# A change to a kernel

A Trainium2 kernel in Tile for eight cores. Each change is traced through the code before it is run; then its result is given, and at the end why.

## The inputs

From the reference program:

~~~python
D_MODEL = 1024
BATCH = 1
SEQ = 1024
DEPTH = 1
CHUNK = 64
QBLK = 128
N_MIXERS = 4
N_MEM = 256
ATT_HEADS = 16
ATT_HD = D_MODEL // ATT_HEADS
ML_HEADS = 4
ML_DK = D_MODEL // 2 // ML_HEADS
ML_DV = D_MODEL // ML_HEADS
GLA_HEADS = 4
GLA_DK = D_MODEL // 2 // GLA_HEADS
GLA_DV = D_MODEL // GLA_HEADS
GLA_RANK = 16
GLA_TAU = 16.0
XA_HEADS = 4
XA_HD = D_MODEL // XA_HEADS
D_FF = 2816
CONV_W = 3
DN_ALPHA = (2.0 * DEPTH) ** 0.25
DN_BETA = (8.0 * DEPTH) ** -0.25
LN_EPS = 1e-5
RMS_EPS = 1e-6
FOX_F_BIAS = 2.0
ML_F_BIAS = 3.0
SB_IN = 3 * D_MODEL
FOX_IN = 3 * D_MODEL + ATT_HEADS
ML_WIDTHS = [ML_HEADS * ML_DK, ML_HEADS * ML_DK, ML_HEADS * ML_DV, ML_HEADS * ML_DV, ML_HEADS, ML_HEADS]
GLA_WIDTHS = [GLA_HEADS * GLA_DK, GLA_HEADS * GLA_DK, GLA_HEADS * GLA_DV, GLA_HEADS * GLA_DV, GLA_RANK]
kernel_name = 'hybrid_sb_fox_mlstm_gla_trunk'
F32 = jnp.float32
_drawn_inputs = setup_float32
def setup_float32(seed: int = 0) -> dict:
    key = jax.random.key(0)
    ks = iter(jax.random.split(key, 32))
    D = D_MODEL
    n_occ = [len(range(m, DEPTH, N_MIXERS)) for m in range(N_MIXERS)]
    nrm = lambda shape, s: jax.random.normal(next(ks), shape, F32) * s
    return {
        'x': jax.random.normal(next(ks), (BATCH, SEQ, D), F32),
        'mem': jax.random.normal(next(ks), (BATCH, N_MEM, D), F32),
        'ln_g': 1.0 + nrm((DEPTH, 3, D), 0.02),
        'ln_b': nrm((DEPTH, 3, D), 0.02),
        'mix_wo': _dense(next(ks), (DEPTH, D, D), D, DN_BETA),
        'sb_win': _dense(next(ks), (n_occ[0], D, SB_IN), D),
        'fox_win': _dense(next(ks), (n_occ[1], D, FOX_IN), D),
        'fox_bf': FOX_F_BIAS + nrm((n_occ[1], ATT_HEADS), 0.1),
        'ml_win': _dense(next(ks), (n_occ[2], D, sum(ML_WIDTHS)), D),
        'ml_bi': nrm((n_occ[2], ML_HEADS), 0.1),
        'ml_bf': ML_F_BIAS + nrm((n_occ[2], ML_HEADS), 0.1),
        'gla_win': _dense(next(ks), (n_occ[3], D, sum(GLA_WIDTHS)), D),
        'gla_wa2': _dense(next(ks), (n_occ[3], GLA_RANK, GLA_HEADS * GLA_DK), GLA_RANK),
        'gla_ba': nrm((n_occ[3], GLA_HEADS * GLA_DK), 0.1),
        'gla_norm_g': 1.0 + nrm((n_occ[3], GLA_DV), 0.02),
        'xa_wq': _dense(next(ks), (DEPTH, D, D), D),
        'xa_wkv': _dense(next(ks), (DEPTH, D, 2 * D), D),
        'xa_wo': _dense(next(ks), (DEPTH, D, D), D, DN_BETA),
        'ffn_up': _dense(next(ks), (DEPTH, D, 2 * D_FF), D),
        'ffn_conv': _dense(next(ks), (DEPTH, CONV_W, 1, 2 * D_FF), CONV_W),
        'ffn_conv_b': nrm((DEPTH, 2 * D_FF), 0.02),
        'ffn_down': _dense(next(ks), (DEPTH, D_FF, D), D_FF, DN_BETA),
    }
def setup_float32(seed=0):
    import zlib
    import numpy as np
    out = dict(_drawn_inputs(seed))
    spreads = {}
    factors = {'ffn_conv_b': 6.444}
    for name, (base, spread) in spreads.items():
        noise = np.random.default_rng([zlib.crc32(name.encode()), seed]).standard_normal(out[name].shape)
        drawn = base * np.exp(spread * noise) if base else spread * noise
        out[name] = __import__('jax').numpy.asarray(drawn.astype(out[name].dtype))
    for name, factor in factors.items():
        out[name] = (out[name] * factor).astype(out[name].dtype)
    return out
def setup_inputs():
    return {k: jnp.asarray(v).astype(jnp.bfloat16) for k, v in setup_float32(0).items()}
~~~

## The kernel

This version passes the check below.

~~~python
import numpy as np
import concourse.bass as bass
from concourse import mybir
from concourse.libnrt import PhysicalAddress, get_dma_mask_from_physical, logical_to_physical_core_id
from concourse.replica_groups import ReplicaGroups
AF = mybir.ActivationFunctionType
ALU = mybir.AluOpType
BF = mybir.dt.bfloat16
F32 = mybir.dt.float32
AX = mybir.AxisListType
ET = mybir.EngineType
ALPHA = 2.0 ** 0.25
LN_EPS = 1e-5
NEG = -30000.0
G8 = [list(range(8))]
def input_shard_spec():
    return {"ffn_down": (None, "hbm", None)}
def _targets(arm):
    me = arm.logical % 8
    base = arm.logical - me
    phys = lambda r: logical_to_physical_core_id(base + r, arm.node_id_4, trn_type="TRN2")
    return me, phys
def _xfer(arm_phys, dst_phys, engines, sem, src, dst):
    pa = PhysicalAddress.from_phys(dst_phys)
    return bass.RemoteDMATransfer(
        dma_engine_mask=engines, srcs=[src],
        dsts=[bass.Dst(dst, rid=pa.rid, pnc=pa.pnc, write_sem=sem.sem)],
        alu_op=bass.HOSTGEN_ALU_COPY)
def _pick(ps, pd, taken, n):
    free = get_dma_mask_from_physical(ps, pd) & ~taken
    mine = [e for e in range(16) if free >> e & 1][:n]
    assert len(mine) == n, (ps, pd, hex(free))
    return sum(1 << e for e in mine)
def kernel(tc, ins, outs):
    nc = tc.nc
    out = outs[0][0]
    x_in = ins["x"][0]
    pid = nc.sync.partition_id()
    pid_all = nc.partition_id()
    par = nc.sync.snap(pid % 2)
    c128 = nc.sync.snap(pid * 128)
    f1408 = nc.sync.snap(par * 1408)
    f11 = nc.sync.snap(par * 11)
    import contextlib
    with tc.sbuf_pool(name="cst", bufs=1) as cst, tc.sbuf_pool(name="wts", bufs=1) as wts, \
         tc.sbuf_pool(name="glo", bufs=1) as glo, tc.sbuf_pool(name="rot", bufs=3) as rot, \
         tc.psum_pool(name="pmm", bufs=6) as pmm, tc.psum_pool(name="po", bufs=2) as po:
        phase_a = contextlib.ExitStack()
        act = phase_a.enter_context(tc.sbuf_pool(name="pha", bufs=1))
        ident = cst.tile([128, 128], BF, name="ident")
        nc.gpsimd.memset(ident[:], 0.0)
        nc.gpsimd.affine_select(out=ident[:], in_=ident[:], compare_op=ALU.not_equal, fill=1.0,
                                base=0, pattern=[[-1, 128]], channel_multiplier=1)
        mstrict = cst.tile([128, 128], BF, name="mstrict")
        nc.gpsimd.memset(mstrict[:], 1.0)
        nc.gpsimd.affine_select(out=mstrict[:], in_=mstrict[:], compare_op=ALU.is_gt, fill=0.0,
                                base=0, pattern=[[1, 128]], channel_multiplier=-1)
        tri = cst.tile([128, 128], BF, name="tri")
        nc.gpsimd.memset(tri[:], -1.0)
        nc.gpsimd.affine_select(out=tri[:], in_=tri[:], compare_op=ALU.is_ge, fill=0.0,
                                base=0, pattern=[[-1, 128]], channel_multiplier=1)
        ones = cst.tile([128, 128], BF, name="ones")
        nc.vector.memset(ones[:], -1.0)
        zero = cst.tile([128, 512], BF, name="zero")
        nc.vector.memset(zero[:], 0.0)
        a_hi = float(np.float32(ALPHA).astype(mybir.dt.np(BF)) if hasattr(mybir.dt, "np") else 1.1875)
        a_lo = ALPHA - a_hi
        dhi = cst.tile([128, 128], BF, name="dhi")
        dlo = cst.tile([128, 128], BF, name="dlo")
        nc.vector.tensor_scalar(out=dhi[:], in0=ident[:], scalar1=a_hi, scalar2=None, op0=ALU.mult)
        nc.vector.tensor_scalar(out=dlo[:], in0=ident[:], scalar1=a_lo, scalar2=None, op0=ALU.mult)
        arow = cst.tile([2, 128], BF, name="arow")
        nc.vector.memset(arow[:], a_lo)
        nc.vector.memset(arow[0:1, :], a_hi)
        mhalf = cst.tile([128, 1], F32, name="mhalf")
        nc.vector.memset(mhalf[:], -0.5)
        win = ins["sb_win"][0].rearrange("(k p) n -> p k n", p=128)
        wqkv = act.tile([128, 3, 8, 128], BF, name="wqkv")
        xn = []
        for i in range(8):
            t = act.tile([128, 1024], BF, name=f"xn{i}", tag="xn", bufs=4)
            xn.append(t)
        def ldx(i):
            nc.sync.dma_start(out=xn[i][:], in_=x_in[i * 128:(i + 1) * 128, :])
        def ldw(j):
            nc.sync.dma_start(out=wqkv[:, j], in_=win[:, :, bass.ds(c128 + j * 1024, 128)])
        with tc.manual_schedule(engines={ET.SP, ET.Activation}):
            for i in (1, 3):
                nc.scalar.dma_start(out=xn[i][:], in_=x_in[i * 128:(i + 1) * 128, :])
            ldx(0); ldx(2); ldw(0); ldw(1)
            for i in range(4, 8):
                ldx(i)
            ldw(2)
            memn = act.tile([128, 2, 1024], BF, name="memn")
            nc.sync.dma_start(out=memn[:], in_=ins["mem"][0].rearrange("(m p) d -> p m d", p=128))
            wkvr = ins["xa_wkv"][0].rearrange("(k p) n -> p k n", p=128)
            wkv = act.tile([128, 2, 8, 128], BF, name="wkv")
            for j in range(2):
                nc.sync.dma_start(out=wkv[:, j], in_=wkvr[:, :, bass.ds(c128 + j * 1024, 128)])
            xown = glo.tile([128, 1024], BF, name="xown")
            nc.sync.dma_start(out=xown[:], in_=x_in[bass.ds(c128, 128), :])
            rowsA = cst.tile([48, 128], BF, name="rowsA")
            rowsB = cst.tile([88, 128], BF, name="rowsB")
            cw = ins["ffn_conv"][0].rearrange("j o (t p) -> (j o) t p", p=128)
            cb = ins["ffn_conv_b"][0].rearrange("(t p) -> t p", p=128)
            small = [(rowsA[0:24, :], lambda: ins["ln_g"][0].rearrange("l (k p) -> (l k) p", p=128)),
                     (rowsA[24:48, :], lambda: ins["ln_b"][0].rearrange("l (k p) -> (l k) p", p=128))]
            brow = cst.tile([2, 1024], BF, name="brow")
            small.append((brow[:], lambda: ins["ln_b"][0, 0:1, :].broadcast_to([2, 1024])))
            for gv in range(2):
                for j in range(4):
                    r = (gv * 4 + j) * 11
                    off = bass.ds(f11 + gv * 22, 11)
                    small.append((rowsB[r:r + 11, :],
                                  (lambda j=j, off=off: cw[j, off, :]) if j < 3 else (lambda off=off: cb[off, :])))
            wo = wts.tile([128, 8, 1024], BF, name="wo", tag="wo")
            wq = wts.tile([128, 8, 1024], BF, name="wq")
            xwo = wts.tile([128, 8, 1024], BF, name="xwo")
            for t, nm in ((wo, "mix_wo"), (wq, "xa_wq"), (xwo, "xa_wo")):
                src = ins[nm][0].rearrange("(k p) n -> p k n", p=128)
                for q in range(4):
                    nc.sync.dma_start(out=t[:, 2 * q:2 * q + 2], in_=src[:, 2 * q:2 * q + 2])
                    if small:
                        dst, src_ = small.pop(0)
                        nc.sync.dma_start(out=dst, in_=src_())
            wup = wts.tile([128, 8, 2816], BF, name="wup")
            wupr = ins["ffn_up"][0].rearrange("(k p) n -> p k n", p=128)
            def ld_wup(i):
                k, gv = i // 2, i % 2
                nc.sync.dma_start(out=wup[:, k, gv * 1408:(gv + 1) * 1408],
                                  in_=wupr[:, k, bass.ds(f1408 + gv * 2816, 1408)])
            N_EARLY = 4
            for i in range(N_EARLY):
                ld_wup(i)
        xT = act.tile([128, 8, 1024], BF, name="xT", tag="big")
        qT = act.tile([128, 1024], BF, name="qT")
        kT = act.tile([128, 1024], BF, name="kT")
        v = act.tile([128, 8, 128], BF, name="v")
        def transpose_x(i, split, pool=None):
            sl = slice(i * 128, (i + 1) * 128)
            for hf in range(2):
                ks = slice(4 * hf, 4 * hf + 4)
                pt = (pool or pmm).tile([128, 4, 128], BF, name="pt", tag="o" if pool else "mm")
                for k in range(4):
                    nc.tensor.transpose(pt[:, k, :], xn[i][:, (4 * hf + k) * 128:(4 * hf + k + 1) * 128], ident[:])
                if split and hf:
                    nc.scalar.activation(xT[:, ks, sl], pt[:], AF.Copy)
                else:
                    nc.vector.tensor_copy(xT[:, ks, sl], pt[:])
        def qk(j, c, on_act=False):
            sl = slice(c * 512, (c + 1) * 512)
            p = po.tile([128, 512], F32, name="pq", tag="o")
            for k in range(8):
                nc.tensor.matmul(p[:], wqkv[:, j, k, :], xT[:, k, sl], start=(k == 0), stop=(k == 7))
            if on_act:
                nc.scalar.activation((qT, kT)[j][:, sl], p[:], AF.Copy, scale=(0.125, 1.0)[j])
            elif j == 0:
                nc.vector.tensor_scalar(out=qT[:, sl], in0=p[:], scalar1=0.125, scalar2=None, op0=ALU.mult)
            else:
                nc.vector.tensor_copy(kT[:, sl], p[:])
        def vproj(c, tbs):
            p = po.tile([128, 2, 128], F32, name="pv", tag="o")
            for i, tb in enumerate(tbs):
                for k in range(8):
                    nc.tensor.matmul(p[:, i, :], xT[:, k, (4 * c + tb) * 128:(4 * c + tb + 1) * 128], wqkv[:, 2, k, :],
                                     start=(k == 0), stop=(k == 7))
            nc.vector.tensor_copy(v[:, 4 * c + tbs[0]:4 * c + tbs[1] + 1, :], p[:])
        units = {}
        for c in range(2):
            for sb in range(4 * c + 4):
                t0 = max(c * 512, sb * 128)
                units[(c, sb)] = (t0, (c + 1) * 512 - t0)
        sp = {}
        for h in range(2):
            for (c, sb), (t0, w) in units.items():
                sp[h, c, sb] = act.tile([128, w], BF, name=f"sp{h}_{c}_{sb}")
        def zmm(p, h, sb, t0, w, start, stop):
            hs = slice(64 * h, 64 * h + 64)
            nc.tensor.matmul(p[:, 0:w], kT[hs, sb * 128:(sb + 1) * 128], qT[hs, t0:t0 + w],
                             start=start, stop=stop)
        def pass1(c, sbs):
            for sb in sbs:
                t0, w = units[c, sb]
                ps = []
                for h in range(2):
                    p = pmm.tile([128, 512], F32, name="pz", tag="mm")
                    zmm(p, h, sb, t0, w, True, True)
                    ps.append(p)
                for h in range(2):
                    nc.scalar.activation(sp[h, c, sb][:], ps[h][:, 0:w], AF.Softplus)
                    if sb * 128 == t0:
                        nc.vector.tensor_tensor(sp[h, c, sb][:, 0:128], sp[h, c, sb][:, 0:128], mstrict[:], op=ALU.mult)
        T, F = {}, {}
        def fold(c, sb, eng):
            t0, w = units[c, sb]
            f = F[c, sb] = act.tile([128, w], BF, name=f"F{c}_{sb}")
            for h in range(2):
                eng.tensor_tensor(f[64 * h:64 * h + 64, :], sp[h, c, sb][0:64, :], sp[h, c, sb][64:128, :], op=ALU.add)
        def tchain(c):
            T[c, 4 * c + 2] = F[c, 4 * c + 3]
            for sb in reversed(range(4 * c + 2)):
                off = units[c, sb + 2][0] - units[c, sb + 1][0]
                t = T[c, sb] = F[c, sb + 1]
                nc.vector.tensor_tensor(t[:, off:], t[:, off:], T[c, sb + 1][:], op=ALU.add)
        oT = glo.tile([128, 1024], BF, name="oT")
        pouts = {}
        def carry(c, sb, h, p):
            if (c, sb) in T:
                t0, w = units[c, sb]
                tw = units[c, sb + 1][1]
                hs = slice(64 * h, 64 * h + 64)
                nc.tensor.matmul(p[:, w - tw:w], ones[hs, :], T[c, sb][hs, :], start=False, stop=False,
                                 skip_group_check=True)
        def full_part(c, sb, h, p):
            t0, w = units[c, sb]
            nc.tensor.matmul(p[:, 0:w], tri[:], sp[h, c, sb][:], start=False, stop=True)
            wt = rot.tile([128, 512], BF, name="wt", tag="wt", bufs=8)
            nc.scalar.activation(wt[:, 0:w], p[:, 0:w], AF.Exp)
            if sb * 128 == t0:
                nc.gpsimd.affine_select(out=wt[:, 0:128], in_=wt[:, 0:128], compare_op=ALU.is_gt, fill=0.0,
                                        base=0, pattern=[[1, 128]], channel_multiplier=-1)
            return wt
        def av(grp, ws):
            for i, (c, sb) in enumerate(grp):
                t0, w = units[c, sb]
                n = 4 * c + 4
                if c not in pouts:
                    pouts[c] = po.tile([128, 512], F32, name="pout", tag="o")
                for h in range(2):
                    nc.tensor.matmul(pouts[c][64 * h:64 * h + 64, 512 - w:512], v[:, sb, 64 * h:64 * h + 64],
                                     ws[2 * i + h][:, 0:w], start=(sb == n - 1), stop=(sb == 0), skip_group_check=True)
                if sb == 0:
                    nc.vector.tensor_copy(oT[:, c * 512:(c + 1) * 512], pouts[c][:])
        pk = {}
        def kmem():
            p = pk[0] = pmm.tile([128, 512], F32, name="pkm", tag="mm")
            for k in range(8):
                nc.tensor.matmul(p[:, 0:256], wkv[:, 0, k, :], memT[:, k, :], start=(k == 0), stop=(k == 7))
        def pass2():
            order = [(0, sb) for sb in reversed(range(4))] + [(1, sb) for sb in reversed(range(8))]
            groups = [order[i:i + 2] for i in range(0, 12, 2)]
            prev = None
            for gi, grp in enumerate(groups):
                ps = []
                for c, sb in grp:
                    t0, w = units[c, sb]
                    for h in range(2):
                        p = pmm.tile([128, 512], F32, name="pw", tag="mm")
                        zmm(p, h, sb, t0, w, True, False)
                        ps.append(p)
                    for h in range(2):
                        carry(c, sb, h, ps[-2 + h])
                ws = [full_part(c, sb, h, ps[2 * i + h]) for i, (c, sb) in enumerate(grp) for h in range(2)]
                if gi == 0:
                    vproj(1, (2, 3))
                if prev:
                    av(*prev)
                prev = (grp, ws)
            kmem()
            av(*prev)
        wup_gate = None
        kvall = glo.tile([128, 8, 512], BF, name="kvall")
        oA = glo.tile([128, 8, 128], BF, name="oA")
        kvm = glo.tile([128, 512], BF, name="kvm")
        stack = contextlib.ExitStack()
        stack.enter_context(tc.manual_schedule(engines={ET.PE, ET.Activation, ET.Pool}))
        def warm(n):
            pw = pmm.tile([128, 512], F32, name="pwarm", tag="mm")
            for i in range(n):
                nc.tensor.matmul(pw[:], ones[:], zero[:], start=True, stop=True)
        gw = cst.tile([128, 1], F32, name="gw")
        nc.scalar.activation(gw[:], mhalf[:], AF.Softplus)
        warm(7)
        for i in range(4):
            transpose_x(i, True)
        qk(0, 0)
        qk(1, 0)
        transpose_x(4, True)
        transpose_x(5, True)
        transpose_x(6, True)
        transpose_x(7, True, po)
        pass1(0, (0, 1, 2))
        qk(0, 1, True)
        vproj(0, (0, 1))
        pass1(0, (3,))
        pass1(1, (0, 1))
        vproj(0, (2, 3))
        pass1(1, (2, 3))
        for sb in (3, 2, 1):
            fold(0, sb, nc.vector)
        qk(1, 1, True)
        memT = act.tile([128, 8, 256], BF, name="memT")
        def mem_transpose(m, pool, tag):
            pt = pool.tile([128, 8, 128], BF, name="ptm", tag=tag)
            for k in range(8):
                nc.tensor.transpose(pt[:, k, :], memn[:, m, k * 128:(k + 1) * 128], ident[:])
            nc.vector.tensor_copy(memT[:, :, m * 128:(m + 1) * 128], pt[:])
        mem_transpose(0, po, "o")
        pass1(1, (7, 6, 5))
        tchain(0)
        for sb in (1, 2, 3):
            fold(1, sb, nc.vector)
        mem_transpose(1, po, "o")
        vproj(1, (0, 1))
        pass1(1, (4,))
        for sb in (7, 6, 5, 4):
            fold(1, sb, nc.vector)
        tchain(1)
        colA = cst.tile([128, 48], F32, name="colA")
        colB = cst.tile([128, 88], F32, name="colB")
        with tc.collective(replica_groups=G8, stream="c0", shared_outs=[kvall[:], oA[:]], sems=2) as cc:
            pass2()
            inc1 = cc.remote_dma_broadcast_einops(oA[:], oT[:].rearrange("p (s f) -> p s f", s=8),
                                                  remote_sem=cc.sems[1], rearrange="R p S f -> S p R f")
            p = pk[0]
            for m in range(2):
                for k in range(8):
                    nc.tensor.matmul(p[:, 256 + m * 128:384 + m * 128], memT[:, k, m * 128:(m + 1) * 128],
                                     wkv[:, 1, k, :], start=(k == 0), stop=(k == 7))
            nc.vector.tensor_copy(kvm[:], p[:])
            inc0 = cc.remote_dma_broadcast_einops(kvall[:], kvm[:], remote_sem=cc.sems[0], repeat="R p f -> S p R f")
            pcol = pmm.tile([128, 136], BF, name="pcol", tag="mm")
            nc.tensor.transpose(pcol[:, 0:48], rowsA[:], ident[0:48, 0:48])
            nc.tensor.transpose(pcol[:, 48:136], rowsB[:], ident[0:88, 0:88])
            nc.vector.tensor_copy(colA[:], pcol[:, 0:48])
            nc.vector.tensor_copy(colB[:], pcol[:, 48:136])
            cc.wait_inc(cc.sems[1], inc1, acquire=[oA[:]])
            cc.wait_inc(cc.sems[0], inc0, acquire=[kvall[:]])
        phase_a.close()
        phase_b = contextlib.ExitStack()
        act = phase_b.enter_context(tc.sbuf_pool(name="phb", bufs=1, reuse_waits="tile"))
        nc.gpsimd.tensor_copy(wup[0:1, N_EARLY // 2, (N_EARLY % 2) * 1408:(N_EARLY % 2) * 1408 + 1], oA[0:1, 0, 0:1])
        gb = act.tile([128, 5, 1024], BF, name="gb")
        wdn = act.tile([128, 11, 1024], BF, name="wdn")
        wdnr = ins["ffn_down"][0].rearrange("(k p) n -> p k n", p=128)
        def ld_gb(i):
            nc.sync.dma_start(out=gb[:, i, :], in_=ins["ln_g"][0, i:i + 1, :].broadcast_to([128, 1024]))
            nc.sync.dma_start(out=gb[:, 2 + i, :], in_=ins["ln_b"][0, i:i + 1, :].broadcast_to([128, 1024]))
        K_EARLY = 6
        stack.enter_context(tc.manual_schedule(engines={ET.SP}))
        nc.sync.dma_start(out=gb[:, 0, :], in_=ins["ln_g"][0, 0:1, :].broadcast_to([128, 1024]))
        ld_wup(N_EARLY)
        for i in range(N_EARLY + 1, 16):
            ld_wup(i)
        ld_gb(1)
        for k in range(K_EARLY):
            nc.sync.dma_start(out=wdn[:, k], in_=wdnr[:, k])
        EORD = (4, 1, 5, 2, 6, 3, 7, 0)
        CUTS = ((0, 512), (512, 832), (832, 1024))
        def proj_banks():
            return [(po if n < 2 else pmm).tile([128, hi - lo], F32, name="ps", tag="o" if n < 2 else "mm")
                    for n, (lo, hi) in enumerate(CUTS)]
        def residual(res):
            ps = proj_banks()
            for n, (lo, hi) in enumerate(CUTS):
                nc.tensor.matmul(ps[n][:], dhi[:], res[:, lo:hi], start=True, stop=False)
                nc.tensor.matmul(ps[n][:], dlo[:], res[:, lo:hi], start=False, stop=False)
            return ps
        def proj(ps, n, lhs, w, ks, first, last):
            lo, hi = CUTS[n]
            for k in ks:
                nc.tensor.matmul(ps[n][:], lhs[:, k, :], w[:, k, lo:hi], start=(k == first), stop=(k == last))
        def ln_stats(ps):
            st = rot.tile([128, 4, 6], F32, name="st", tag="st")
            for i, src in enumerate((ps[0][:, 0:256], ps[0][:, 256:512], ps[1][:], ps[2][:])):
                nc.vector.bn_stats(st[:, i, :], src)
            mv = rot.tile([128, 2], F32, name="mv", tag="mv")
            nc.vector.bn_aggr(mv[:], st[:].rearrange("p a b -> p (a b)"))
            rs = rot.tile([128, 1], F32, name="rs", tag="rs")
            ve = rot.tile([128, 1], F32, name="ve", tag="ve")
            nc.vector.tensor_scalar(out=ve[:], in0=mv[:, 1:2], scalar1=LN_EPS, scalar2=None, op0=ALU.add)
            nc.gpsimd.tensor_tensor(rs[:], ve[:], mhalf[:], op=ALU.pow)
            return mv, rs
        def ln_nb(mv, rs):
            nb = rot.tile([128, 1], F32, name="nb", tag="nb")
            nc.vector.scalar_tensor_tensor(nb[:], mv[:, 0:1], -1.0, rs[:], op0=ALU.mult, op1=ALU.mult)
            return nb
        def layer_norm(ps, li, dst):
            mv, rs = ln_stats(ps)
            nm = rot.tile([128, 1], F32, name="nmu", tag="nmu")
            nc.vector.tensor_scalar(out=nm[:], in0=mv[:, 0:1], scalar1=-1.0, scalar2=None, op0=ALU.mult)
            cen = act.tile([128, 1024], BF, name=f"cen{li}")
            lo, hi = CUTS[0]
            nc.scalar.activation(cen[:, lo:hi], ps[0][:], AF.Identity, bias=nm[:])
            dg = act.tile([128, 128], BF, name=f"dg{li}")
            def centre(n, a, b):
                lo = CUTS[n][0]
                nc.vector.tensor_scalar(out=cen[:, lo + a:lo + b], in0=ps[n][:, a:b], scalar1=mv[:, 0:1],
                                        scalar2=None, op0=ALU.subtract)
            centre(1, 0, 320)
            nc.vector.tensor_scalar(out=dg[:], in0=ident[:], scalar1=rs[:], scalar2=None, op0=ALU.mult)
            centre(2, 0, 192)
            for ks, eng in (((4, 5), 0), ((1, 2), 1), ((6, 7), 0), ((3, 0), 1)):
                pt = pmm.tile([128, 2, 128], F32, name="ptn", tag="mm")
                for j, k in enumerate(ks):
                    nc.tensor.matmul(pt[:, j, :], cen[:, k * 128:(k + 1) * 128], dg[:], start=True, stop=True)
                for j, k in enumerate(ks):
                    g = colA[:, li * 8 + k:li * 8 + k + 1]
                    b = colA[:, 24 + li * 8 + k:25 + li * 8 + k]
                    if eng:
                        nc.scalar.activation(dst(k), pt[:, j, :], AF.Identity, bias=b, scale=g)
                    else:
                        nc.vector.tensor_scalar(out=dst(k), in0=pt[:, j, :], scalar1=g, scalar2=b,
                                                op0=ALU.mult, op1=ALU.add)
            return cen, rs
        def natural(cen, rs, li):
            h = act.tile([128, 1024], BF, name=f"h{li}")
            nc.gpsimd.tensor_tensor(h[:], cen[:], gb[:, li, :], op=ALU.mult)
            nc.gpsimd.tensor_scalar(out=h[:], in0=h[:], scalar1=rs[:], scalar2=None, op0=ALU.mult)
            nc.gpsimd.tensor_tensor(h[:], h[:], gb[:, 2 + li, :], op=ALU.add)
            return h
        ps = residual(xown)
        for n in range(3):
            proj(ps, n, oA, wo, range(8), None, 7)
        warm(7)
        stack.enter_context(tc.manual_schedule(engines={ET.DVE}))
        h1T = act.tile([128, 8, 128], BF, name="h1T")
        cen1, rs1 = layer_norm(ps, 0, lambda k: h1T[:, k, :])
        cg1 = act.tile([128, 1024], BF, name="cg1")
        nc.gpsimd.tensor_tensor(cg1[:], cen1[:], gb[:, 0, :], op=ALU.mult)
        da1 = act.tile([128, 128], BF, name="da1")
        nc.vector.tensor_scalar(out=da1[:], in0=ident[:], scalar1=rs1[:], scalar2=ALPHA, op0=ALU.mult, op1=ALU.mult)
        def x_residual(n, first):
            lo, hi = CUTS[n]
            if first:
                nc.tensor.matmul(xps[n][:], arow[:], brow[:, lo:hi], start=True, stop=False)
            else:
                nc.tensor.matmul(xps[n][:], da1[:], cg1[:, lo:hi], start=False, stop=False)
        XP = act.tile([128, 8, 130], BF, name="XP")
        Ho = act.tile([128, 8, 2], BF, name="Ho")
        Hp = act.tile([128, 8, 2], BF, name="Hp")
        nc.gpsimd.memset(Ho[:], 0.0)
        nc.gpsimd.memset(Hp[:], 0.0)
        pair = tc.collective(replica_groups=G8, stream="c2", shared_outs=[XP[:], Ho[:], Hp[:]], sems=3)
        cc = pair.__enter__()
        qx = act.tile([128, 8, 128], BF, name="qx")
        pr = act.tile([128, 4, 256], BF, name="pr")
        prT = act.tile([128, 4, 2, 128], BF, name="prT")
        oxT = act.tile([128, 8, 128], BF, name="oxT")
        pq = [pmm.tile([128, 2, 128], F32, name=f"pqx{i}", tag="mm") for i in range(4)]
        psc, exs, sms = {}, {}, {}
        def qmm(d, k):
            nc.tensor.matmul(pq[d // 2][:, d % 2, :], wq[:, k, d * 128:(d + 1) * 128], h1T[:, k, :],
                             start=(k == EORD[0] and d % 2 == 0), stop=(k == EORD[7]), skip_group_check=True)
        def qhead(hh):
            for k in EORD[4:]:
                for d in (2 * hh, 2 * hh + 1):
                    qmm(d, k)
            dst = qx[:, 2 * hh:2 * hh + 2, :]
            if hh == 2:
                nc.vector.tensor_copy(dst, pq[hh][:])
            else:
                nc.scalar.activation(dst, pq[hh][:], AF.Copy)
        nms = {}
        def scores(hh):
            p = psc[hh] = pmm.tile([128, 256], F32, name="psc", tag="mm")
            for j in range(2):
                nc.tensor.matmul(p[:], qx[:, 2 * hh + j, :], kvall[:, 2 * hh + j, 0:256], start=(j == 0), stop=(j == 1))
        def rowmax(hh):
            mx = rot.tile([128, 1], F32, name="mx", tag="mx", bufs=4)
            nc.vector.reduce_max(mx[:], psc[hh][:], axis=AX.X)
            nms[hh] = rot.tile([128, 1], F32, name="nm", tag="nm", bufs=4)
            nc.vector.tensor_scalar(out=nms[hh][:], in0=mx[:], scalar1=-0.0625, scalar2=None, op0=ALU.mult)
        def expo(hh):
            sms[hh] = rot.tile([128, 1], F32, name="sm", tag="sm", bufs=4)
            exs[hh] = rot.tile([128, 256], BF, name="ex", tag="ex", bufs=3)
            nc.scalar.activation(exs[hh][:], psc[hh][:], AF.Exp, bias=nms[hh][:], scale=0.0625, accum_out=sms[hh][:])
        def probs(hh):
            ri = rot.tile([128, 1], F32, name="ri", tag="ri", bufs=4)
            nc.vector.reciprocal(ri[:], sms[hh][:])
            nc.vector.tensor_scalar(out=pr[:, hh, :], in0=exs[hh][:], scalar1=ri[:], scalar2=None, op0=ALU.mult)
        def ptrans(hh):
            pt = pmm.tile([128, 2, 128], BF, name="ptp", tag="mm")
            for m in range(2):
                nc.tensor.transpose(pt[:, m, :], pr[:, hh, m * 128:(m + 1) * 128], ident[:])
            nc.vector.tensor_copy(prT[:, hh], pt[:])
        def pv(hh):
            p = pmm.tile([128, 2, 128], F32, name="pox", tag="mm")
            for j in range(2):
                for m in range(2):
                    nc.tensor.matmul(p[:, j, :], kvall[:, 2 * hh + j, 256 + m * 128:384 + m * 128], prT[:, hh, m, :],
                                     start=(m == 0), stop=(m == 1))
            nc.scalar.activation(oxT[:, 2 * hh:2 * hh + 2, :], p[:], AF.Copy)
        def xhead(hh, ns=(0, 1, 2)):
            for n in ns:
                proj(xps, n, oxT, xwo, (2 * hh, 2 * hh + 1), None, 7)
        xps = proj_banks()
        x_residual(0, True)
        for k in EORD[:4]:
            for d in range(8):
                qmm(d, k)
        qhead(0)
        qhead(1)
        scores(0)
        rowmax(0)
        expo(0)
        qhead(2)
        scores(1)
        rowmax(1)
        qhead(3)
        scores(2)
        expo(1)
        probs(0)
        rowmax(2)
        x_residual(1, True)
        x_residual(2, True)
        ptrans(0)
        scores(3)
        expo(2)
        x_residual(0, False)
        probs(1)
        pv(0)
        rowmax(3)
        x_residual(1, False)
        x_residual(2, False)
        expo(3)
        ptrans(1)
        xhead(0, (0,))
        probs(2)
        pv(1)
        xhead(0, (1, 2))
        ptrans(2)
        probs(3)
        xhead(1, (0,))
        pv(2)
        ptrans(3)
        xhead(1, (1, 2))
        pv(3)
        for n in range(3):
            xhead(2, (n,))
            xhead(3, (n,))
        ps = xps
        nc.scalar.activation(gw[:], mhalf[:], AF.Gelu_apprx_tanh)
        warm(7)
        X2 = act.tile([128, 2, 8, 130], BF, name="X2")
        nc.gpsimd.memset(X2[:, :, :, 0:2], 0.0)
        cen2, rs2 = layer_norm(ps, 1, lambda k: X2[:, 0, k, 2:130])
        Lh = act.tile([128, 8, 2], BF, name="Lh")
        nc.vector.tensor_copy(Lh[:], X2[:, 0, :, 128:130])
        if True:
            s_x, s_o, s_p = cc.sems
            NX = 8
            for arm in tc.SwitchCoreId([ET.Pool], n=512):
                me, phys = _targets(arm)
                ps_ = phys(me)
                tr = []
                taken = 0
                def add(dst_rank, n, sem, src, dst):
                    nonlocal taken
                    m = _pick(ps_, phys(dst_rank), taken, n)
                    taken |= m
                    tr.append(_xfer(ps_, phys(dst_rank), m, sem, src, dst))
                Lf = Lh[:].rearrange("p k t -> p (k t)")
                add(me ^ 1, NX, s_x, X2[:, 0].rearrange("p k t -> p (k t)"), XP[:].rearrange("p k t -> p (k t)"))
                if me < 7:
                    add(me + 1, 1, s_o, Lf, Ho[:].rearrange("p k t -> p (k t)"))
                    add((me + 1) ^ 1, 1, s_p, Lf, Hp[:].rearrange("p k t -> p (k t)"))
                cc.remote_dma_fused(tr)
            for arm in tc.SwitchCoreId([ET.Pool], n=512):
                me, phys = _targets(arm)
                cc.wait_inc(s_x, NX, acquire=[XP[:]])
                if me > 0:
                    cc.wait_inc(s_o, 1, acquire=[Ho[:]])
                if (me ^ 1) > 0:
                    cc.wait_inc(s_p, 1, acquire=[Hp[:]])
        pair.__exit__(None, None, None)
        nc.gpsimd.tensor_copy(wdn[0:1, K_EARLY, 0:1], XP[0:1, 0, 2:3])
        for k in range(K_EARLY, 11):
            nc.sync.dma_start(out=wdn[:, k], in_=wdnr[:, k])
        ld_gb(2)
        X3 = act.tile([128, 8, 132], BF, name="X3")
        nc.vector.tensor_copy(X3[:, :, 2:130], XP[:, :, 2:130])
        nc.vector.tensor_copy(X3[:, :, 130:132], Ho[:])
        nc.vector.tensor_copy(X3[:, :, 0:2], Hp[:])
        nc.vector.tensor_copy(X2[:, 1, :, 2:130], XP[:, :, 2:130])
        nc.gpsimd.tensor_copy(X2[:, 0, :, 0:2], Ho[:])
        nc.gpsimd.tensor_copy(X2[:, 1, :, 0:2], Hp[:])
        h2 = natural(cen2, rs2, 1)
        aT = act.tile([128, 11, 2, 128], BF, name="aT")
        SPLIT = 4
        pu = {}
        def wsl(t, gv, k):
            return wup[:, k, gv * 1408 + t * 128:gv * 1408 + (t + 1) * 128]
        def own(banks):
            for t, gv in banks:
                pu[t, gv] = (po if t == 0 else pmm).tile([128, 2, 130], F32, name="pu", tag="o" if t == 0 else "mm")
            for i, k in enumerate(EORD):
                for t, gv in banks:
                    nc.tensor.matmul(pu[t, gv][:, 1, 2:130], wsl(t, gv, k), X2[:, 0, k, 2:130], start=(i == 0),
                                     stop=(i == 7), skip_group_check=True)
        own([(0, 0), (0, 1), (1, 0), (1, 1)])
        own([(t, gv) for t in range(2, SPLIT) for gv in range(2)])
        def gate(t, g, val):
            gl = rot.tile([128, 2, 128], BF, name="gl", tag="gl", bufs=2)
            nc.scalar.activation(gl[:], g[:], AF.Gelu_apprx_tanh)
            nc.vector.tensor_tensor(aT[:, t], gl[:], val[:], op=ALU.mult)
        for t in range(11):
            res = []
            for gv in range(2):
                if t < SPLIT:
                    p = pu[t, gv]
                    pf = p[:].rearrange("p s t -> p (s t)")
                    for i, k in enumerate(EORD):
                        nc.tensor.matmul(pf[:, 0:132], wsl(t, gv, k), X3[:, k, :], start=(i == 0), stop=(i == 7),
                                         skip_group_check=True)
                else:
                    p = pmm.tile([128, 2, 130], F32, name="pu", tag="mm")
                    for k in range(8):
                        nc.tensor.matmul(p[:], wsl(t, gv, k), X2[:, :, k, :], start=(k == 0), stop=(k == 7))
                col = lambda j, gv=gv: colB[:, (gv * 4 + j) * 11 + t:(gv * 4 + j) * 11 + t + 1]
                u = rot.tile([128, 2, 128], F32, name="u", tag="u", bufs=4)
                nc.scalar.activation(u[:], p[:, :, 2:130], AF.Identity, bias=col(3), scale=col(2))
                res.append((p, col, u))
            for p, col, u in res:
                nc.vector.scalar_tensor_tensor(u[:], p[:, :, 1:129], col(1), u[:], op0=ALU.mult, op1=ALU.add)
            for i, (p, col, u) in enumerate(res):
                uo = rot.tile([128, 2, 128], BF, name="uo", tag="uo", bufs=6)
                nc.vector.scalar_tensor_tensor(uo[:], p[:, :, 0:128], col(0), u[:], op0=ALU.mult, op1=ALU.add)
                res[i] = uo
            if t:
                gate(t - 1, *prev)
            prev = res
        gate(10, *prev)
        allo = wts.tile([128, 7, 1024], BF, name="allo", tag="wo")
        part = act.tile([128, 1024], BF, name="part")
        pp = [po.tile([128, 512], F32, name="pdp", tag="o") for n in range(2)]
        for t in range(10):
            for n in range(2):
                nc.tensor.matmul(pp[n][:], aT[:, t, 0 if t < SPLIT else 1, :], wdn[:, t, n * 512:(n + 1) * 512], start=(t == 0), stop=False)
        for n in range(2):
            nc.tensor.matmul(pp[n][:], aT[:, 10, 1, :], wdn[:, 10, n * 512:(n + 1) * 512], start=False, stop=True)
        nc.scalar.activation(part[:, 0:512], pp[0][:], AF.Copy)
        nc.vector.tensor_copy(part[:, 512:1024], pp[1][:])
        PR = act.tile([128, 1024], BF, name="PR")
        with tc.collective(replica_groups=G8, stream="c3", shared_outs=[PR[:]], sems=1) as cc:
            for arm in tc.SwitchCoreId([ET.Pool], n=512):
                me, phys = _targets(arm)
                m = _pick(phys(me), phys(me ^ 1), 0, 8)
                cc.remote_dma_fused([_xfer(phys(me), phys(me ^ 1), m, cc.sems[0], part[:], PR[:])])
            cc.wait_inc(cc.sems[0], 8, acquire=[PR[:]])
        R2 = act.tile([128, 1024], BF, name="R2")
        for n in range(2):
            sl = slice(n * 512, (n + 1) * 512)
            nc.vector.scalar_tensor_tensor(R2[:, sl], h2[:, sl], ALPHA, PR[:, sl], op0=ALU.mult, op1=ALU.add)
        ps = [pmm.tile([128, hi - lo], F32, name="ps", tag="mm") for lo, hi in CUTS]
        def down(n, ts):
            lo, hi = CUTS[n]
            for t in ts:
                nc.tensor.matmul(ps[n][:], aT[:, t, 1 if t < SPLIT else 0, :], wdn[:, t, lo:hi], start=(t == 0), stop=(t == 10))
        for n in range(3):
            down(n, range(8))
        for n, (lo, hi) in enumerate(CUTS):
            nc.tensor.matmul(ps[n][:], ident[:], R2[:, lo:hi], start=False, stop=False)
            down(n, range(8, 11))
        fin = act.tile([128, 1024], BF, name="fin")
        n3 = act.tile([128, 1024], BF, name="n3")
        ARRIVE = (1, 5, 4, 6, 7, 3, 2)
        lanes = lambda phys, r: bin(get_dma_mask_from_physical(phys(r), phys(0))).count("1")
        HALF = 512
        def send(cc, cols):
            for arm in tc.SwitchCoreId([ET.Pool], n=512):
                me, phys = _targets(arm)
                if me:
                    m = _pick(phys(me), phys(0), 0, lanes(phys, me))
                    cc.remote_dma_fused([_xfer(phys(me), phys(0), m, cc.sems[me - 1 + (7 if cols.start else 0)], fin[:, cols],
                                               allo[:, me - 1, cols])])
                elif cols.start == 0:
                    cc.wait_entry_barrier(synchronizes=[])
        mv, rs = ln_stats(ps)
        nm = rot.tile([128, 1], F32, name="nmu", tag="nmu")
        nc.vector.tensor_scalar(out=nm[:], in0=mv[:, 0:1], scalar1=-1.0, scalar2=None, op0=ALU.mult)
        nc.vector.scalar_tensor_tensor(n3[:, 0:512], ps[0][:], mv[:, 0:1], gb[:, 2, 0:512], op0=ALU.subtract,
                                       op1=ALU.mult)
        s1, s2 = (slice(*CUTS[n]) for n in (1, 2))
        nc.scalar.activation(n3[:, s2], ps[2][:], AF.Identity, bias=nm[:])
        nc.gpsimd.tensor_tensor(n3[:, s2], n3[:, s2], gb[:, 2, s2], op=ALU.mult)
        nb = ln_nb(mv, rs)
        nc.vector.scalar_tensor_tensor(fin[:, 0:512], n3[:, 0:512], rs[:], gb[:, 4, 0:512], op0=ALU.mult, op1=ALU.add)
        last = tc.collective(replica_groups=G8, stream="c4", shared_outs=[allo[:]], sems=14)
        cc = last.__enter__()
        send(cc, slice(0, HALF))
        nc.scalar.activation(n3[:, s1], ps[1][:], AF.Identity, bias=nb[:], scale=rs[:])
        nc.vector.tensor_tensor(n3[:, s1], n3[:, s1], gb[:, 2, s1], op=ALU.mult)
        nc.vector.scalar_tensor_tensor(fin[:, s2], n3[:, s2], rs[:], gb[:, 4, s2], op0=ALU.mult, op1=ALU.add)
        nc.vector.tensor_tensor(fin[:, s1], n3[:, s1], gb[:, 4, s1], op=ALU.add)
        send(cc, slice(HALF, 1024))
        for arm in tc.SwitchCoreId([ET.Pool], n=512):
            me, phys = _targets(arm)
            if not me:
                for hf in range(2):
                    for r in ARRIVE:
                        cc.wait_inc(cc.sems[r - 1 + 7 * hf], lanes(phys, r),
                                    acquire=[allo[:, r - 1, hf * HALF:(hf + 1) * HALF]])
        last.__exit__(None, None, None)
        def write(eng, r, n, hf):
            cols = slice(hf * HALF, (hf + 1) * HALF)
            dst = out[r * 128:(r + n) * 128, cols].rearrange("(r p) c -> p r c", p=128)
            eng.dma_start(out=dst, in_=allo[:, r - 1:r - 1 + n, cols] if r else fin[:, cols].unsqueeze(1))
        with tc.If(pid_all == 0):
            for r, n, hf in ((5, 1, 0), (6, 2, 0), (4, 1, 0), (4, 2, 1), (6, 2, 1)):
                write(nc.scalar, r, n, hf)
            for r, n, hf in ((0, 1, 0), (0, 1, 1), (1, 1, 0), (1, 1, 1), (2, 2, 0), (2, 2, 1)):
                write(nc.sync, r, n, hf)
        stack.close()
        phase_b.close()
~~~

## The check

Each version is built for the chip and then run in the instruction-level simulator with its race detector on. The run must end, and the outputs must be finite and agree with the reference within bounds. A version can fail by a data race, a semaphore race, a deadlock, NaN or inf, wrong values, a read of memory that it has not written, or a refusal by the build. The simulator fills memory that was never written with NaN and refuses most reads of bytes that still belong to an earlier tile. Tile gives a tile its slot at its first write; tiles of one tag take their slots in the order in which the code first writes them, while other ready work may be reordered; a deadlock over slots is found when the kernel is built.

## Change 1, to the kernel above

~~~diff
--- before.py
+++ after.py
@@ -76,23 +76,20 @@
         nc.vector.memset(mhalf[:], -0.5)
         win = ins["sb_win"][0].rearrange("(k p) n -> p k n", p=128)
         wqkv = act.tile([128, 3, 8, 128], BF, name="wqkv")
-        xn = []
-        for i in range(8):
-            t = act.tile([128, 1024], BF, name=f"xn{i}", tag="xn", bufs=4)
-            xn.append(t)
-        def ldx(i):
-            nc.sync.dma_start(out=xn[i][:], in_=x_in[i * 128:(i + 1) * 128, :])
+        xT = act.tile([128, 8, 1024], BF, name="xT", tag="big")
+        memT = act.tile([128, 8, 256], BF, name="memT")
+        def ldx(c, hf):
+            nc.sync.dma_start_transpose(out=xT[:, 4 * hf:4 * hf + 4, c * 512:(c + 1) * 512],
+                                        in_=x_in[c * 512:(c + 1) * 512, hf * 512:(hf + 1) * 512])
         def ldw(j):
-            nc.sync.dma_start(out=wqkv[:, j], in_=win[:, :, bass.ds(c128 + j * 1024, 128)])
+            nc.scalar.dma_start(out=wqkv[:, j], in_=win[:, :, bass.ds(c128 + j * 1024, 128)])
         with tc.manual_schedule(engines={ET.SP, ET.Activation}):
-            for i in (1, 3):
-                nc.scalar.dma_start(out=xn[i][:], in_=x_in[i * 128:(i + 1) * 128, :])
-            ldx(0); ldx(2); ldw(0); ldw(1)
-            for i in range(4, 8):
-                ldx(i)
-            ldw(2)
-            memn = act.tile([128, 2, 1024], BF, name="memn")
-            nc.sync.dma_start(out=memn[:], in_=ins["mem"][0].rearrange("(m p) d -> p m d", p=128))
+            for j in range(3):
+                ldw(j)
+            for c in range(2):
+                for hf in range(2):
+                    ldx(c, hf)
+            nc.sync.dma_start_transpose(out=memT[:], in_=ins["mem"][0])
             wkvr = ins["xa_wkv"][0].rearrange("(k p) n -> p k n", p=128)
             wkv = act.tile([128, 2, 8, 128], BF, name="wkv")
             for j in range(2):
@@ -129,24 +126,12 @@
                 k, gv = i // 2, i % 2
                 nc.sync.dma_start(out=wup[:, k, gv * 1408:(gv + 1) * 1408],
                                   in_=wupr[:, k, bass.ds(f1408 + gv * 2816, 1408)])
-            N_EARLY = 4
+            N_EARLY = 1
             for i in range(N_EARLY):
                 ld_wup(i)
-        xT = act.tile([128, 8, 1024], BF, name="xT", tag="big")
         qT = act.tile([128, 1024], BF, name="qT")
         kT = act.tile([128, 1024], BF, name="kT")
         v = act.tile([128, 8, 128], BF, name="v")
-        def transpose_x(i, split, pool=None):
-            sl = slice(i * 128, (i + 1) * 128)
-            for hf in range(2):
-                ks = slice(4 * hf, 4 * hf + 4)
-                pt = (pool or pmm).tile([128, 4, 128], BF, name="pt", tag="o" if pool else "mm")
-                for k in range(4):
-                    nc.tensor.transpose(pt[:, k, :], xn[i][:, (4 * hf + k) * 128:(4 * hf + k + 1) * 128], ident[:])
-                if split and hf:
-                    nc.scalar.activation(xT[:, ks, sl], pt[:], AF.Copy)
-                else:
-                    nc.vector.tensor_copy(xT[:, ks, sl], pt[:])
         def qk(j, c, on_act=False):
             sl = slice(c * 512, (c + 1) * 512)
             p = po.tile([128, 512], F32, name="pq", tag="o")
@@ -270,42 +255,30 @@
                 nc.tensor.matmul(pw[:], ones[:], zero[:], start=True, stop=True)
         gw = cst.tile([128, 1], F32, name="gw")
         nc.scalar.activation(gw[:], mhalf[:], AF.Softplus)
-        warm(7)
-        for i in range(4):
-            transpose_x(i, True)
+        warm(11)
         qk(0, 0)
         qk(1, 0)
-        transpose_x(4, True)
-        transpose_x(5, True)
-        transpose_x(6, True)
-        transpose_x(7, True, po)
+        vproj(0, (0, 1))
         pass1(0, (0, 1, 2))
+        vproj(0, (2, 3))
         qk(0, 1, True)
-        vproj(0, (0, 1))
         pass1(0, (3,))
-        pass1(1, (0, 1))
-        vproj(0, (2, 3))
-        pass1(1, (2, 3))
         for sb in (3, 2, 1):
             fold(0, sb, nc.vector)
+        pass1(1, (0, 1))
         qk(1, 1, True)
-        memT = act.tile([128, 8, 256], BF, name="memT")
-        def mem_transpose(m, pool, tag):
-            pt = pool.tile([128, 8, 128], BF, name="ptm", tag=tag)
-            for k in range(8):
-                nc.tensor.transpose(pt[:, k, :], memn[:, m, k * 128:(k + 1) * 128], ident[:])
-            nc.vector.tensor_copy(memT[:, :, m * 128:(m + 1) * 128], pt[:])
-        mem_transpose(0, po, "o")
+        pass1(1, (2, 3))
+        tchain(0)
         pass1(1, (7, 6, 5))
-        tchain(0)
         for sb in (1, 2, 3):
             fold(1, sb, nc.vector)
-        mem_transpose(1, po, "o")
         vproj(1, (0, 1))
         pass1(1, (4,))
         for sb in (7, 6, 5, 4):
             fold(1, sb, nc.vector)
         tchain(1)
+        late = cst.tile([1, 1], BF, name="late")
+        nc.gpsimd.tensor_copy(late[:], sp[1, 1, 2][0:1, 0:1])
         colA = cst.tile([128, 48], F32, name="colA")
         colB = cst.tile([128, 88], F32, name="colB")
         with tc.collective(replica_groups=G8, stream="c0", shared_outs=[kvall[:], oA[:]], sems=2) as cc:
@@ -336,7 +309,7 @@
         def ld_gb(i):
             nc.sync.dma_start(out=gb[:, i, :], in_=ins["ln_g"][0, i:i + 1, :].broadcast_to([128, 1024]))
             nc.sync.dma_start(out=gb[:, 2 + i, :], in_=ins["ln_b"][0, i:i + 1, :].broadcast_to([128, 1024]))
-        K_EARLY = 6
+        K_EARLY = 4
         stack.enter_context(tc.manual_schedule(engines={ET.SP}))
         nc.sync.dma_start(out=gb[:, 0, :], in_=ins["ln_g"][0, 0:1, :].broadcast_to([128, 1024]))
         ld_wup(N_EARLY)
~~~

### Trace

1. Hunks in order.
 - Hunk 1: `xn` (tag "xn", 4 slots of 2 KiB) and `memn` go. `xT` and `memT` move up and are filled by `nc.sync.dma_start_transpose`. `ldw` moves from `nc.sync` to `nc.scalar`.
 - Hunk 2: `N_EARLY` goes from 4 to 1; the old `xT` line and `transpose_x` go.
 - Hunk 3: `warm(11)`; the PE transposes go; projections, `pass1`, `fold` and `tchain(0)` are reordered; `mem_transpose` goes; `late` is added in `cst` with a Pool copy from `sp[1, 1, 2]`.
 - Hunk 4: `K_EARLY` goes from 6 to 4.

2. Do the transposes give the old contents? The old code left `xT[p, k, t] = x[t, 128k + p]`. `ldx(c, hf)` reads rows c*512 to c*512+511 and columns hf*512 to hf*512+511, and writes `xT[:, 4*hf:4*hf+4, c*512:(c+1)*512]`, shape [128, 4, 512]. A 512 by 512 source transposes to 512 feature rows, folded as 4 blocks of 128 partitions. Call (0,0) fills k 0..3, t 0..511; (0,1) fills k 4..7; (1,1) fills k 4..7, t 512..1023. The four calls tile `xT` exactly. `memT` is [128, 8, 256] from [256, 1024], with 8 blocks of 128. The fold inside the builder's call is not printed, but the shapes admit the block order that the consumers use.

3. Are the transposes legal? The Trainium skill (DMA page) asks for an HWDGE issuer, an SBUF destination, a 2-byte dtype, a partition count that is a multiple of 16, and 32-byte alignment. The issuer is SP, the tiles are BF, and the offsets are multiples of 1024 bytes. Two transposing streams corrupt each other, but all five calls are on `nc.sync`, so there is one stream. That closes on the five `nc.sync` lines.

4. Transposes beside remote writes: can the c0 broadcast meet them? `late` reads `sp[1, 1, 2]`, which is softplus of `kT` block 2 against `qT` columns 512 to 1023. `qk(0, 1, True)` made those columns from all eight k of `xT` at c=1, and `qk(1, 0)` covers c=0. So Pool passes `late` only after all four x transposes. `memT` is not covered by that read. Its own consumer `kmem()` precedes the last `av` in PE order, and `inc1` sends `oT`, so this core's data leaves after the `memT` transpose has landed. Tile also serializes transposes against remote-DMA sends. No transpose waits on Pool, so no cycle forms here.

5. The `ldw` move. The new line is `nc.scalar.dma_start(out=wqkv[:, j], in_=win[:, :, bass.ds(c128 + j * 1024, 128)])`. Who holds `c128`? Its definition is unchanged: `pid = nc.sync.partition_id()` and `c128 = nc.sync.snap(pid * 128)`. Both calls are on SP. Before the change every access with `c128`, `f1408` or `f11` was issued by `nc.sync`: the old `ldw`, `wkv`, `xown`, the small rows and `ld_wup`. The scalar queue's own loads were `x_in[i * 128:(i + 1) * 128, :]` with a Python integer.

6. Could the same value reach Activation? Each engine has its own sequencer and instruction stream, as the Trainium skill's architecture page says, and snapped values are per engine. The kernel itself makes the distinction: `pid_all = nc.partition_id()` feeds `tc.If(pid_all == 0)`, inside which both `nc.scalar` and `nc.sync` write. No printed line snaps `pid * 128` on Activation, and no line rebuilds `c128` from `pid_all`. For j = 0, 1, 2 the source offset is the SP register plus 0, 1024, 2048, so each of the three Activation DMAs names a register that Activation never loaded. A builder that checks operands refuses at the first of them. Whether it instead carries the value across engines is not printed.

7. Slots after the reorder. Tag "o" (2 slots) is taken by `qk(0,0)`, `qk(1,0)`, `vproj(0,(0,1))`, `vproj(0,(2,3))`, `qk(0,1)`, `qk(1,1)`, `vproj(1,(0,1))`, then `vproj(1,(2,3))` and the `pouts`. Each of the projection tiles is copied out by DVE or ACT with no need of a later PE instruction. Tag "mm" (6 slots): one warm tile with no reader, then pairs of `pz`, each drained by a Softplus in the same order. `qk(0, 1, True)` stands after the six softplus of `pass1(0,(0,1,2))` on both PE and ACT. No cycle.

8. Data order after the reorder. `pass1(0,(3,))` needs only c=0 of `qT` and `kT`. `pass1(1,(0,1))` follows `qk(0,1)`. `pass1(1,(7,6,5))` follows `qk(1,1)`. `fold(0, sb)` for 3, 2, 1 follows all of `pass1(0, ...)`, and `tchain(0)` uses F(0,1), F(0,2), F(0,3), all traced earlier. F(1,1) to F(1,7) exist before `tchain(1)`. `v` blocks 0..5 are written before pass2 and 6..7 in its first group, before group 2 reaches sb 7 of c=1. Nothing reads an unwritten block.

9. Gates. `N_EARLY` = 1: the early load is i=0 (k 0, gv 0). The Pool marker goes to `wup[0:1, 0, 1408:1409]`, inside `ld_wup(1)`, which overwrites it; the loop covers 2..15. All 16 pieces load. `K_EARLY` = 4: wdn 0..3 load early, the marker is in k=4, and `range(4, 11)` covers the rest. Both close.

10. Space. Phase A shrinks by 12 KiB. Phase B in bytes: wts 94208, glo 15360, cst about 5984, rot about 19200, phb 76288; `late` adds 32 if padded to that. The total is about 211072 against about 208 KiB, so it fits.

11. `late` itself: Pool reads SBUF and writes SBUF, [1,1] BF, with its source written by ACT in `pass1(1,(2,3))`. ACT does not wait on Pool there, so it is safe.

12. Weighing. The transposes, slots, gates and space close. What stays open is `c128`: an SP-snapped value used by three Activation DMAs, with nothing printed that gives Activation that value. It would be met first, at build time, before any simulated step. The forecast is a refusal by the build, with real doubt, because expression lowering might supply the value.

Verdict before the run: the build refuses it (chance of passing: 45 in 100).

### Result

The version was refused by the build.

~~~text
AssertionError: Invalid engine Activation for AP AP(tensor=DRamTensorHandle(name='sb_win', shape=VecI64([1, 1024, 3072]), dtype=dt.bfloat16, base_partition=0, manual_sbuf_range=None, manual_base_name=None, donated_from=None), offset=RuntimeValue(val=BinaryOp(left=RuntimeValue(val=RegisterHandle(name="SP_tmp_partition_id_94", engine=SP), min_val=0, max_val=7, guaranteed_mod_val=0, out_of_modulus=1), right=RuntimeValue(val=128, min_val=128, max_val=128, guaranteed_mod_val=0, out_of_modulus=128), op=mult), min_val=0, max_val=896, guaranteed_mod_val=0, out_of_modulus=128), ap=[[3072, 128], [393216, 8], [1, 128]], const_val=None, runtime_checks=(), dep_tracking_offset=None)
~~~

## Trying a fix

Steps 5 and 6 found this: the message's `SP_tmp_partition_id_94` times 128, at most 896, is `c128`, and the refused `sb_win` access is `ldw(0)` on Activation. The repair must supply an Activation-held offset; moving `ldw` back to `nc.sync` would undo the change.

~~~diff
--- before.py
+++ after.py
@@ -40,4 +40,5 @@
     par = nc.sync.snap(pid % 2)
     c128 = nc.sync.snap(pid * 128)
+    a128 = nc.scalar.snap(nc.scalar.partition_id() * 128)
     f1408 = nc.sync.snap(par * 1408)
     f11 = nc.sync.snap(par * 11)
@@ -83,5 +84,5 @@
                                         in_=x_in[c * 512:(c + 1) * 512, hf * 512:(hf + 1) * 512])
         def ldw(j):
-            nc.scalar.dma_start(out=wqkv[:, j], in_=win[:, :, bass.ds(c128 + j * 1024, 128)])
+            nc.scalar.dma_start(out=wqkv[:, j], in_=win[:, :, bass.ds(a128 + j * 1024, 128)])
         with tc.manual_schedule(engines={ET.SP, ET.Activation}):
             for j in range(3):
~~~

All three `ldw` calls now take an offset that Activation owns, with the same range of 0 to 896, and every other use of `c128` stays on `nc.sync`. The new value costs Activation a register and no SBUF. The refusal came at the first load, so the transposes' block order and their ordering against the c0 broadcast have not been tested yet. They carry the remaining risk. Chance of passing: 77 in 100.

The patched version passed the check.

The pass confirms that `a128` mends all three `ldw` loads and that no second fault lay behind the refusal in this check; the patched version was not run on a chip. The patch cures the fault and adds no wait between engines. It gives up no part of the change, since the `wqkv` loads stay on Activation. The printed code shows no other place to mend. The hunks passed together, so the run tested none of them alone.

## Why change 1 failed

The rule that decides the case is the builder's, and the refusal shows it: an address expression held in one engine's register may be used only by an instruction of that engine. The skill's architecture page gives the background, that each engine has its own sequencer and instruction stream. In the passing kernel `ldw` issued from `nc.sync`, the register's owner, and the scalar queue's x loads used Python integers.

On a chip. The build refuses this version, so no program exists and nothing reaches a chip.

The trace in hindsight. The forecast of a refusal was right. Steps 5 and 6 decided it. Step 6 left open whether the builder "carries the value across engines"; the result settles that it does not. Step 4's "No transpose waits on Pool" agrees with the code: all five transposes stand before the first collective, so Tile's serialization makes the later sends wait for them and not the reverse. Step 2 rested on the unprinted fold of the transpose call and step 10 on an approximate total; the patched version, which keeps those lines, passed the same check, so neither is a fault there.

To carry over. When a DMA with a runtime offset moves to another engine's queue, find which engine's `partition_id` and `snap` made each register in its access pattern; the new issuer needs its own.
